# Two modulated mixers with top-k expert layers, then a three-branch block

A Trainium2 kernel in Tile, and a series of changes to it. Each change is traced through the code, then its result is given.

The kernel keeps activations with channels on the partitions and runs `mixer_ab`, `peers`, `mixer_c`, `peers` and `block2` in turn. `gemm` loads a 1024-column weight block into `rawp`, `split` makes F32R halves `hi` and `lo` in `hlp` on the scalar and vector engines, and `acc3` adds three products per row block in a PSUM tile. PSUM is shared out as two `psA`, two `psB` and four `psF` slots of one bank each. Most of the modulation vectors `self.mod` are built by small steps queued in `self.side`, which `fill` pops between other work. Tile derives all waits from the reads and writes of tiles and gives each tile its slot at its first write.

## The inputs

The reference program's inputs, by name, type and shape:

~~~text
x: float32 [1, 256, 1024]
c: float32 [1, 1024]
ctx: float32 [1, 256, 1024]
c_ctx: float32 [1024]
w_mod: float32 [2, 1024, 6144]
b_mod: float32 [2, 6144]
ln_w: float32 [2, 2, 1024]
ln_b: float32 [2, 2, 1024]
ab_w_in: float32 [1, 1024, 2832]
ab_gate_b: float32 [1, 2, 2, 4]
ab_norm_w: float32 [1, 512]
ab_sink: float32 [1, 8]
ab_w_out: float32 [1, 1024, 1024]
gla_w_in: float32 [1, 1024, 3104]
gla_gate_up: float32 [1, 2, 16, 512]
gla_gate_b: float32 [1, 2, 512]
gla_norm_w: float32 [1, 1024]
gla_w_out: float32 [1, 1024, 1024]
peer_wq: float32 [2, 1024, 2048]
peer_keys: float32 [2, 8, 2, 128, 128]
peer_u: float32 [2, 16384, 1024]
peer_v: float32 [2, 16384, 1024]
norm_mix_g_2: float32 [1, 1024]
w_in_2: float32 [1, 1024, 10256]
b_gate_2: float32 [1, 3, 1024]
gmlp_ln_g_2: float32 [1, 1024]
gmlp_ln_b_2: float32 [1, 1024]
gmlp_w_s_2: float32 [1, 8, 128, 128]
gmlp_b_s_2: float32 [1, 8, 128]
lru_conv_w_2: float32 [1, 4, 1024]
lru_conv_b_2: float32 [1, 1024]
lru_w_r_2: float32 [1, 8, 128, 128]
lru_b_r_2: float32 [1, 1024]
lru_w_i_2: float32 [1, 8, 128, 128]
lru_b_i_2: float32 [1, 1024]
lru_lambda_2: float32 [1, 1024]
ssd_conv_w_2: float32 [1, 4, 2048]
ssd_conv_b_2: float32 [1, 2048]
ssd_dt_bias_2: float32 [1, 16]
ssd_a_log_2: float32 [1, 16]
ssd_d_2: float32 [1, 16]
ssd_norm_g_2: float32 [1, 1024]
w_branch_a_2: float32 [1, 1024, 1024]
w_branch_b_2: float32 [1, 1024, 1024]
w_branch_c_2: float32 [1, 1024, 1024]
w_out_2: float32 [1, 1024, 1024]
norm_mlp_g_2: float32 [1, 1024]
w_mlp_up_2: float32 [1, 1024, 4096]
w_mlp_down_2: float32 [1, 4096, 1024]
final_norm_g_2: float32 [1024]
~~~

## The kernel

This version passes the check below. Parts that the changes do not touch are left out, as marked.

~~~python
import math
from contextlib import ExitStack
import numpy as np
import concourse.bass as bass
import concourse.tile as tile
from concourse import mybir
F32 = mybir.dt.float32
F32R = mybir.dt.float32r
F16 = mybir.dt.float16
U32 = mybir.dt.uint32
I32 = mybir.dt.int32
AF = mybir.ActivationFunctionType
OP = mybir.AluOpType
PSUM = bass.MemoryType.PSUM
DRAM = bass.MemoryType.DRAM
D = 1024
S = 256
T2 = 512
ALPHA = 4.0 ** 0.25
BIG = 1e30
WSCALE = 2.0 ** 15
class Vecs:
    def __init__(self):
        self.cols, self.at, self.n = [], {}, 0
    def add(self, name, a):
        a = np.asarray(a)
        self.at[name] = (self.n, a.shape[1])
        self.cols.append(a)
        self.n += a.shape[1]
    def chan(self, name, v):
        self.add(name, np.asarray(v).reshape(-1, 128).T)
def units(w, kblocks=8):
    k, n = w.shape
    a = w.reshape(k // 1024, 8, 128, n // 128, 128)
    return a.transpose(3, 0, 2, 1, 4).reshape(-1, 128, 1024)
def wide(w):
    k, n = w.shape
    a = w.reshape(4, 2, 128, n // 512, 512)
    return a.transpose(3, 0, 2, 1, 4).reshape(-1, 128, 1024)
def spread(a, at, n=128):
    out = np.zeros((n,) + a.shape[1:], np.float32)
    out[at] = a
    return out
AB_AT = np.cumsum([0, 512, 512, 512, 512, 16, 512, 128, 128])
QA_ORDER = np.concatenate([np.r_[j * 64:(j + 1) * 64, (j + 4) * 64:(j + 5) * 64] for j in range(4)])
GATE_AT = np.concatenate([np.arange(4) + 64 * t + 32 * d for d in range(2) for t in range(2)])
DT_AT = np.arange(16)
LEVELS = (64, 32, 16, 8, 4, 2, 1)
LOW_AT = np.r_[0:16, 32:48]
IN2 = np.cumsum([0, 1024, 1024, 1024, 1024, 1024, 2048, 16, 3072])
CAND_ROWS = [16 // (p + 1) for p in range(16)]
CAND_OFF = np.concatenate([[0], np.cumsum(CAND_ROWS)])
def constants():
    c = Vecs()
    p = np.arange(128)
    lower = (p[:, None] > p[None, :]).astype(np.float32)
    c.add("ident", np.eye(128, dtype=np.float32))
    c.add("iota", np.tile(np.arange(128, dtype=np.float32), (128, 1)))
    c.add("ngt", lower * np.float32(-BIG))
    c.add("swap", np.eye(128, dtype=np.float32)[p ^ 1])
    c.add("gt", lower * np.float32(BIG))
    c.add("lt", lower.T * np.float32(BIG))
    c.add("nlt", lower.T * np.float32(-BIG))
    inv = np.float32(10000.0) ** (-np.arange(16, dtype=np.float32) / np.float32(16))
    pos = np.arange(S)
    ang = np.concatenate([(pos // 64).astype(np.float32)[:, None] * inv,
                          (pos % 64).astype(np.float32)[:, None] * inv], -1)
    dim = p % 64
    c.add("cos", np.cos(ang).T[dim // 2])
    c.add("sin", np.sin(ang).T[dim // 2] * np.where(dim % 2, 1, -1).astype(np.float32)[:, None])
    sel = np.zeros((128, 8, 128), np.float32)
    for d in range(2):
        for h in range(4):
            sel[32 * d + h, d * 4 + h] = 1
    c.add("sel", sel.reshape(128, 1024))
    lvl = [((p[:, None] // (2 * b) == p[None, :] // (2 * b)) & (p[:, None] // b != p[None, :] // b)) for b in LEVELS]
    c.add("lvl", np.stack(lvl, 1).astype(np.float32).reshape(128, -1))
    sel = np.zeros((128, 16, 128), np.float32)
    sel[np.arange(16), np.arange(16)] = 1
    c.add("sel16", sel.reshape(128, 2048))
    return c
def vectors(x):
    v = Vecs()
    for l in range(2):
        v.chan(f"b_mod{l}", x["b_mod"][l])
        for i in range(2):
            v.chan(f"ln_w{l}{i}", x["ln_w"][l, i])
            v.chan(f"ln_b{l}{i}", x["ln_b"][l, i])
    v.chan("ab_norm_w", x["ab_norm_w"][0])
    v.add("gate_b", spread(np.asarray(x["ab_gate_b"][0]).reshape(16, 1), GATE_AT))
    v.add("sink", np.broadcast_to(np.asarray(x["ab_sink"][0])[None, :], (128, 8)))
    for d in range(2):
        v.chan(f"gla_b{d}", x["gla_gate_b"][0, d])
    v.chan("gla_norm_w", x["gla_norm_w"][0])
    for n in ("norm_mix_g", "lru_conv_b", "lru_b_r", "lru_b_i", "lru_lambda", "ssd_conv_b", "ssd_norm_g", "norm_mlp_g",
              "b_gate"):
        v.chan(n, x[n + "_2"][0])
    for n in ("lru_conv_w", "ssd_conv_w"):
        for i in range(4):
            v.chan(f"{n}{i}", x[n + "_2"][0, i])
    v.chan("ssd_d", np.repeat(x["ssd_d_2"][0], 64))
    v.chan("final_norm_g", x["final_norm_g_2"])
    for n in ("ssd_dt_bias", "ssd_a_log"):
        v.add(n, spread(x[n + "_2"][0][:, None], DT_AT))
    return v
def layout(x):
    x = {k: np.asarray(v) for k, v in x.items()}
    f = {}
    chan = lambda a: a.T.reshape(8, 128, -1).transpose(1, 0, 2)
    f["xT"] = np.concatenate([chan(x["ctx"][0]), chan(x["x"][0])], -1)
    f["cvec"] = np.stack([x["c"][0].reshape(8, 128).T, x["c_ctx"].reshape(8, 128).T], -1)
    f["vec"] = np.concatenate(vectors(x).cols, 1)
    f["cst"] = np.concatenate(constants().cols, 1)
    f["w_mod"] = np.stack([units(x["w_mod"][l]) for l in range(2)])
    w = x["ab_w_in"][0]
    part = [w[:, a:b] for a, b in zip(AB_AT[:-1], AB_AT[1:])]
    f["ab_q"], f["ab_k"], f["ab_v"], f["ab_o"] = units(part[0]), units(part[1]), wide(part[2]), units(part[3])
    f["ab_g"] = units(spread(part[4].T, GATE_AT).T)
    f["ab_qa"], f["ab_ka"], f["ab_va"] = units(part[5][:, QA_ORDER]), units(part[6]), units(part[7])
    wo = x["ab_w_out"][0]
    f["wq"] = np.stack([units(x["peer_wq"][l]) for l in range(2)])
    f["keys"] = x["peer_keys"].reshape(2, 16, 128, 128).transpose(0, 3, 1, 2)
    f["u"] = x["peer_u"].reshape(2, 128, 128, 8, 128).transpose(0, 1, 4, 3, 2).reshape(2, 128, 128, 1024)
    f["v"] = x["peer_v"].reshape(2, 128, 128, 1024)
    f["ab_wo"] = units(np.concatenate([wo[:512], wo[512:][QA_ORDER]]))
    w = x["gla_w_in"][0]
    f["gla_q"], f["gla_k"], f["gla_v"] = units(w[:, :512]), units(w[:, 512:1024]), wide(w[:, 1024:2048])
    f["gla_g"] = units(w[:, 2048:3072])
    f["gla_low"] = units(spread(w[:, 3072:].T, LOW_AT).T)
    f["gla_up"] = spread(x["gla_gate_up"][0].reshape(32, 512), LOW_AT, 64)
    f["gla_wo"] = units(x["gla_w_out"][0])
    w = x["w_in_2"][0]
    part = [w[:, a:b] for a, b in zip(IN2[:-1], IN2[1:])]
    for n, a in zip(("u", "v", "xb", "gt", "z", "xbc", "dt", "gate"), part):
        f["in_" + n] = wide(a) if n == "v" else units(spread(a.T, DT_AT).T) if n == "dt" else units(a)
    f["gmlp_ln"] = np.stack([x["gmlp_ln_g_2"][0], x["gmlp_ln_b_2"][0]])
    f["gmlp_w"] = x["gmlp_w_s_2"][0].transpose(2, 0, 1)
    f["gmlp_b"] = x["gmlp_b_s_2"].reshape(1, 8, 128)
    f["lru_w"] = np.stack([x["lru_w_r_2"][0], x["lru_w_i_2"][0]]).transpose(2, 0, 1, 3)
    for n in ("a", "b", "c"):
        f["w_br_" + n] = units(x[f"w_branch_{n}_2"][0])
    f["w_out2"], f["w_up"], f["w_down"] = units(x["w_out_2"][0]), units(x["w_mlp_up_2"][0]), units(x["w_mlp_down_2"][0])
    return {k: np.ascontiguousarray(v) for k, v in f.items()}
class K:
    def __init__(self, ctx, tc, A, dbg=()):
        self.ctx, self.tc, self.nc, self.A, self.dbg = ctx, tc, tc.nc, A, dbg
        nc = self.nc
        pool = lambda name, bufs, **kw: ctx.enter_context(tc.tile_pool(name=name, bufs=bufs, **kw))
        self.keep = pool("keep", 1)
        self.rawp = pool("rawp", 4)
        self.hlp = pool("hlp", 2)
        self.sm = pool("sm", 2)
        self.psA = pool("psA", 2, space=PSUM)
        self.psB = pool("psB", 2, space=PSUM)
        self.psF = pool("psF", 4, space=PSUM)
        self.vecs, self.csts = vectors_at, constants_at
        self.vec = self.keep.tile([128, A["vec"].shape[1]], F32, name="vec")
        nc.scalar.dma_start(self.vec, A["vec"])
        n = constants_at["swap"][0]
        self.cst = self.keep.tile([128, n], F32, name="cst")
        nc.scalar.dma_start(self.cst, A["cst"][:, :n])
        self.ident = self.C("ident")
        self.ones = self.keep.tile([128, 128], F32, name="ones")
        nc.vector.memset(self.ones, 1.0)
        self.inv = self.keep.tile([128, 1], F32, name="inv")
        nc.vector.memset(self.inv, 1.0 / 1024)
        self.mh = self.keep.tile([128, 1], F32, name="mh")
        nc.vector.memset(self.mh, -0.5)
        self.dram = pool("dram", 1, space=DRAM)
        self.sres = [self.dram.tile([128, 4, 4, 128], F32, name=f"sres{i}") for i in range(4)]
        self.xres = self.dram.tile([128, 2, 8, 256], F32, name="xres")
    def V(self, name):
        a, n = self.vecs[name]
        return self.vec[:, a:a + n]
    def C(self, name):
        a, n = self.csts[name]
        if a >= constants_at["swap"][0]:
            a -= self.cst2_at
            return self.cst2[:, a:a + n]
        return self.cst[:, a:a + n]
    def mm(self, out, lhsT, rhs, start, stop, **kw):
        return self.nc.tensor.matmul(out, lhsT, rhs, start=start, stop=stop, **kw)
    def load(self, src):
        raw = self.rawp.tile([128, 1024], F32, name="raw")
        self.nc.sync.dma_start(raw, src)
        return raw
    def split(self, raw):
        hi = self.hlp.tile([128, 1024], F32R, name="hi")
        lo = self.hlp.tile([128, 1024], F32R, name="lo")
        self.nc.scalar.copy(hi, raw)
        self.nc.vector.tensor_tensor(lo, raw, hi.bitcast(F32), op=OP.subtract)
        return hi, lo
    def unit(self, src):
        hi, lo = self.split(self.load(src))
        return hi.rearrange("p (k m) -> p k m", k=8), lo.rearrange("p (k m) -> p k m", k=8)
    def acc3(self, out, a, b, start, stop, **kw):
        self.mm(out, a[0], b[0], start, False, **kw)
        self.mm(out, a[0], b[1], False, False, **kw)
        self.mm(out, a[1], b[0], False, stop, **kw)
    def gemm(self, ps, src, h, t0, t1, start=True, stop=True, m=128):
        hi, lo = self.unit(src)
        self.fill(self.fills)
        for k in range(8):
            self.acc3(ps, (hi[:, k, :m], lo[:, k, :m]), (h[0][:, k, t0:t1], h[1][:, k, t0:t1]),
                      start and k == 0, stop and k == 7)
    def gemm_nat(self, pss, srcs, h, t0):
        for u in range(4):
            raw = self.load(srcs[u])
            hi, lo = self.split(raw)
            hi = hi.rearrange("p (k n) -> p k n", k=2)
            lo = lo.rearrange("p (k n) -> p k n", k=2)
            for kk in range(2):
                k = 2 * u + kk
                for i, ps in enumerate(pss):
                    c = slice(t0 + i * 128, t0 + (i + 1) * 128)
                    self.acc3(ps, (h[0][:, k, c], h[1][:, k, c]), (hi[:, kk], lo[:, kk]), k == 0, k == 7)
    def pair(self, pool, name, T):
        return (pool.tile([128, 8, T], F32R, name=name + "_hi"), pool.tile([128, 8, T], F32R, name=name + "_lo"))
    def to_pair(self, pr, k, src, t=slice(None)):
        self.nc.scalar.copy(pr[0][:, k, t], src)
        self.nc.vector.tensor_tensor(pr[1][:, k, t], src, pr[0][:, k, t].bitcast(F32), op=OP.subtract)
    def pf(self, shape=(128, 512), name="pf"):
        return self.psF.tile(list(shape), F32, name=name, tag="f")
    def pa(self, shape=(128, 512), name="pa"):
        return self.psA.tile(list(shape), F32, name=name, tag="a")
    def pb(self, shape=(128, 512), name="pb"):
        return self.psB.tile(list(shape), F32, name=name, tag="b")
    def dump(self, name, ap):
        if name in self.dbg:
            self.nc.sync.dma_start(self.A[name], ap)
    def col_stat(self, ps, blk, k, K, nb, inv):
        for b in range(nb):
            self.mm(ps[:, b:b + 1], blk[:, b * 128:(b + 1) * 128], inv, k == 0 and b == 0, k == K - 1,
                    skip_group_check=True)
    def bcast(self, nat, nb, pool, ps):
        dg = pool.tile([128, nb, 128], F32, name="dg", tag="t2k", bufs=4)
        self.nc.vector.tensor_tensor(dg, self.ident[:, None, :].to_broadcast([128, nb, 128]),
                                     nat[:, :, None].to_broadcast([128, nb, 128]), op=OP.mult)
        self.mm(ps, self.ones, dg.rearrange("p b t -> p (b t)"), True, True)
    def rstd(self, ps, nb, eps):
        v = self.sm.tile([128, nb], F32, name="rs_v")
        o = self.sm.tile([128, nb], F32, name="rs_o")
        self.nc.vector.tensor_scalar(v, ps, float(eps), None, op0=OP.add)
        self.nc.gpsimd.tensor_tensor(o, v, self.mh.to_broadcast([128, nb]), op=OP.pow)
        return o
    def layernorm(self, r, T, w, b, pool, emit):
        nc, nb = self.nc, T // 128
        ps = self.pa((128, nb), "ln_m")
        for k in range(8):
            self.col_stat(ps, r[:, k], k, 8, nb, self.inv)
        mn = self.sm.tile([128, nb], F32, name="ln_mn")
        nc.vector.tensor_copy(mn, ps)
        mb = self.pb((128, T), "ln_mb")
        self.bcast(mn, nb, pool, mb)
        ps = self.pa((128, nb), "ln_v")
        for k in range(8):
            nc.vector.tensor_tensor(r[:, k], r[:, k], mb, op=OP.subtract)
            sq = pool.tile([128, T], F32, name="ln_sq", tag="t2k", bufs=4)
            nc.scalar.activation(sq, r[:, k], AF.Square)
            self.col_stat(ps, sq, k, 8, nb, self.inv)
        rs = self.rstd(ps, nb, 1e-5)
        rb = self.pb((128, T), "ln_rb")
        self.bcast(rs, nb, pool, rb)
        for k in range(8):
            nc.vector.tensor_tensor(r[:, k], r[:, k], rb, op=OP.mult)
            nc.scalar.activation(r[:, k], r[:, k], AF.Identity, bias=b[:, k:k + 1], scale=w[:, k:k + 1])
            emit(k)
    def silu_c(self):
        nc = self.nc
        self.sc = self.keep.tile([128, 8, 2], F32, name="silu_c")
        cv = self.sm.tile([128, 8, 2], F32, name="cv")
        nc.sync.dma_start(cv, self.A["cvec"])
        nc.scalar.activation(self.sc, cv, AF.Silu)
        self.mod = {}
        self.side = []
        self.fills = 0
    def mods(self, l, g):
        for s_ in self.mod_steps(l, g):
            s_()
    def fill(self, n=1):
        for _ in range(min(n, len(self.side))):
            self.side.pop(0)()
    def mod_steps(self, l, g):
        st = {}
        def part(i):
            if i == 0:
                st["ps"] = self.pa((128, 8, 2), "ps_mod")
            ps = st["ps"]
            w = self.load(self.A["w_mod"][l, g * 8 + i]).rearrange("p (k m) -> p k m", k=8)
            for k in range(8):
                self.mm(ps[:, i, :], w[:, k, :], self.sc[:, k, :], k == 0, k == 7)
            if i == 7:
                self.mod_end(l, g, ps)
        return [lambda i=i: part(i) for i in range(8)]
    def mod_end(self, l, g, ps):
        nc = self.nc
        m = self.keep.tile([128, 8, 2], F32, name=f"mod{l}{g}")
        nc.vector.tensor_tensor(m, ps, self.V(f"b_mod{l}")[:, g * 8:g * 8 + 8, None].to_broadcast([128, 8, 2]),
                                op=OP.add)
        if g in (1, 4):
            nc.vector.tensor_scalar(m, m, 1.0, None, op0=OP.add)
        self.mod[l, g] = m
    def modulate(self, out, src, l, g, k, T):
        sh, sc = self.mod[l, g], self.mod[l, g + 1]
        for a, j in (((0, 256), 1), ((256, 512), 0)):
            if T == 256:
                a = (0, 256)
                if j:
                    continue
            self.nc.vector.tensor_scalar(out[:, a[0]:a[1]], src[:, a[0]:a[1]], sc[:, k, j:j + 1], sh[:, k, j:j + 1],
                                         op0=OP.mult, op1=OP.add)
    def mixer_ab(self):
        nc, A = self.nc, self.A
        with ExitStack() as st:
            P = st.enter_context(self.tc.tile_pool(name="ab", bufs=1, reuse_waits="tile"))
            W = st.enter_context(self.tc.tile_pool(name="abw", bufs=2, reuse_waits="tile"))
            n0, n1, n2 = (constants_at[x][0] for x in ("swap", "sel", "lvl"))
            abc = P.tile([128, n2 - n0], F32, name="abc")
# ... lines 319 to 321 left out
            X = P.tile([128, 8, T2], F32, name="X")
# ... lines 323 to 327 left out
            for k in range(8):
                hm = W.tile([128, T2], F32, name="hm", tag="t2k", bufs=4)
# ... lines 330 to 334 left out
            self.fills = 1
            pg = self.pf()
            self.gemm(pg, A["ab_g"][0], h, 0, T2)
            li = P.tile([64, T2], F32, name="li")
            z = W.tile([64, T2], F32, name="gz", tag="t2k", bufs=4)
            e = W.tile([64, T2], F32, name="ge", tag="t2k", bufs=4)
            gb = self.V("gate_b")
            nc.scalar.activation(li, pg[0:64], AF.Identity, bias=gb[0:64], scale=1.0)
            gb2 = P.tile([64, 1], F32, name="gb2")
            nc.scalar.copy(gb2, gb[64:128])
            nc.scalar.activation(z, pg[64:128], AF.Identity, bias=gb2, scale=1.0)
            nc.scalar.activation(e, z, AF.Abs)
            nc.scalar.activation(e, e, AF.Exp, scale=-1.0)
            nc.scalar.activation(e, e, AF.Ln, bias=1.0)
            nc.vector.tensor_scalar(z, z, 0.0, None, op0=OP.min)
            nc.vector.tensor_tensor(z, z, e, op=OP.subtract)
            on = P.tile([64, T2], F32, name="on")
            nc.vector.memset(on, 1.0)
            F = P.tile([64, T2], F32, name="F")
            M = P.tile([64, T2], F32, name="M")
            for t_ in (F, M):
                nc.vector.memset(t_, 0.0)
            def scan(out, src, op):
                nc.vector.tensor_tensor_scan(out[0:4], on[0:4], src[0:4], 0.0, op0=OP.mult, op1=op)
                r = slice(32, 36)
                nc.vector.tensor_tensor_scan(out[r, 0:256][:, ::-1], on[r, 0:256], src[r, 0:256][:, ::-1], 0.0,
                                             op0=OP.mult, op1=op)
                nc.vector.tensor_tensor_scan(out[r, 256:512][:, ::-1], on[r, 0:256], src[r, 256:512][:, ::-1],
                                             out[r, 0:1], op0=OP.mult, op1=op)
# ... lines 364 to 373 left out
            aN = P.tile([128, 4, 64], F32, name="aN")
            nc.vector.tensor_copy(aN, pn[:, 0])
            emN = P.tile([128, 4, 64], F32, name="emN")
            nc.scalar.activation(emN, pn[:, 1], AF.Exp, scale=-1.0)
            qT = P.tile([128, 4, T2], F32, name="qT")
            kT = P.tile([128, 4, T2], F32, name="kT")
            va = P.tile([128, 4, 4, 129], F32, name="va")
            for i in range(4):
                ps = self.pf()
                self.gemm(ps, A["ab_q"][i], h, 0, T2)
                nc.scalar.copy(qT[:, i], ps)
                ps = self.pf()
                self.gemm(ps, A["ab_k"][i], h, 0, T2)
# ... lines 387 to 390 left out
            for b in range(4):
                nc.scalar.copy(va[:, b, :, 0:128], pv[b].rearrange("p (h e) -> p h e", h=4))
            self.dump("d_F", F)
            self.dump("d_M", M)
            hs = P.tile([128, 4, 512], F32, name="hs")
            for hd in range(4):
                Ss = []
                for sb in range(4):
                    t0 = 0 if sb < 2 else 256
                    ps = self.pf()
                    self.mm(ps[:, t0:], kT[:, hd, sb * 128:(sb + 1) * 128], qT[:, hd, t0:], True, True)
                    s_ = W.tile([128, T2], F32, name=f"Ss{sb}")
                    nc.scalar.copy(s_[:, t0:], ps[:, t0:])
                    Ss.append(s_)
                for d in range(2):
                    r = 32 * d + hd
                    pm = self.pb()
                    self.mm(pm, sel[0:64, d * 4 + hd, :], M, True, True)
                    bm = W.tile([128, 4, 128], F32, name="bm")
                    nc.vector.tensor_tensor(bm, pm.rearrange("p (b t) -> p b t", b=4),
                                            self.C("lt" if d else "gt")[:, None, :].to_broadcast([128, 4, 128]),
                                            op=OP.add)
                    Ws = []
                    for sb in range(4):
                        w_ = W.tile([128, 4, 128], F32, name=f"Ws{sb}")
                        bias = aN[:, sb, r:r + 1]
                        nc.scalar.activation(w_[:, sb], bm[:, sb], AF.Exp, bias=bias, scale=-1.0)
                        if d == 0:
                            runs = [(sb + 1, 4)] if sb < 3 else []
                        else:
                            runs = {0: [(2, 4)], 1: [(0, 1), (2, 4)], 2: [], 3: [(2, 3)]}[sb]
                        for b0, b1 in runs:
                            nc.scalar.activation(w_[:, b0:b1], pm.rearrange("p (b t) -> p b t", b=4)[:, b0:b1],
                                                 AF.Exp, bias=bias, scale=-1.0)
                        use = sorted([sb] + [b for r_ in runs for b in range(*r_)])
                        i = 0
                        while i < len(use):
                            j = i
                            while j + 1 < len(use) and use[j + 1] == use[j] + 1:
                                j += 1
                            c = slice(use[i], use[j] + 1)
                            nc.vector.tensor_tensor(w_[:, c], w_[:, c],
                                                    Ss[sb].rearrange("p (b t) -> p b t", b=4)[:, c], op=OP.mult)
                            i = j + 1
                        Ws.append((w_, use))
                    for half in range(2):
# ... lines 437 to 442 left out
                        den = self.sm.tile([128, 2, 1], F32, name="den")
# ... lines 444 to 454 left out
            qa = P.tile([128, 4, T2], F32, name="qa")
            ka = P.tile([128, T2], F32, name="ka")
            van = P.tile([128, 4, 128], F32, name="van")
            def rope(dst, raw):
                ps = self.pb((128, 256), "rope")
                self.mm(ps, self.C("swap"), raw[:, 256:512], True, True)
                t_ = W.tile([128, 256], F32, name="rp")
                nc.vector.tensor_tensor(t_, ps, self.C("sin"), op=OP.mult)
                nc.vector.tensor_tensor(dst[:, 256:512], raw[:, 256:512], self.C("cos"), op=OP.mult)
                nc.vector.tensor_tensor(dst[:, 256:512], dst[:, 256:512], t_, op=OP.add)
# ... lines 465 to 470 left out
            vaT = W.tile([128, T2], F32, name="vaT", tag="t2k", bufs=4)
            nc.scalar.copy(vaT, ps)
            pt = self.pb((128, 4, 128), "pt")
            for b in range(4):
                nc.tensor.transpose(pt[:, b], vaT[:, b * 128:(b + 1) * 128], self.ident)
            nc.scalar.copy(van, pt)
            for i in range(4):
                ps = self.pf()
                self.gemm(ps, A["ab_qa"][i], h, 0, T2)
                nc.scalar.activation(qa[:, i], ps, AF.Copy, scale=0.125)
                rope(qa[:, i], qa[:, i])
            oT = P.tile([128, 4, T2], F32, name="oT")
# ... lines 483 to 487 left out
            for i in range(4):
                po = self.pa((128, 4, 128), "po")
                for g in range(2):
                    hd = i + 4 * g
                    rows = slice(64 * g, 64 * g + 64)
                    for qb in range(4):
                        nk = 2 if qb < 2 else 4
                        ps = self.pf()
                        masked = qb >= 2
                        self.mm(ps[:, :nk * 128], qa[rows, i, qb * 128:(qb + 1) * 128], ka[rows, :nk * 128],
                                True, not masked, skip_group_check=True)
                        if qb == 2:
                            self.mm(ps[:, 384:512], self.ident, self.C("nlt"), False, True, skip_group_check=True)
                        if qb == 3:
                            self.mm(ps[:, 256:384], self.ident, self.C("ngt"), False, True, skip_group_check=True)
                        mx = self.sm.tile([128, 4], F32, name="mx")
                        sk = self.V("sink")[:, hd:hd + 1]
                        nc.vector.tensor_reduce(mx[:, 0:1], ps[:, :nk * 128], mybir.AxisListType.X, OP.max)
                        nc.vector.tensor_scalar(mx[:, 1:2], mx[:, 0:1], sk, -1.0, op0=OP.max, op1=OP.mult)
                        p_ = W.tile([128, T2], F32, name="p_", tag="t2k", bufs=4)
                        nc.scalar.activation(p_[:, :nk * 128], ps[:, :nk * 128], AF.Exp, bias=mx[:, 1:2],
                                             accum_out=mx[:, 2:3])
                        nc.scalar.activation(mx[:, 3:4], sk, AF.Exp, bias=mx[:, 1:2])
                        nc.vector.tensor_tensor(mx[:, 2:3], mx[:, 2:3], mx[:, 3:4], op=OP.add)
                        nc.vector.reciprocal(mx[:, 2:3], mx[:, 2:3])
                        dg = W.tile([128, 128], F32, name="adg")
                        nc.vector.tensor_scalar(dg, self.ident, mx[:, 2:3], None, op0=OP.mult)
                        pt = self.pb((128, 4, 128), "pt")
                        for b in range(nk):
                            self.mm(pt[:, b], p_[:, b * 128:(b + 1) * 128], dg, True, True)
                        pT = W.tile([128, 4, 128], F32, name="pT", tag="t2k", bufs=4)
                        nc.vector.tensor_copy(pT[:, :nk], pt[:, :nk])
                        for b in range(nk):
                            self.mm(po[rows, qb], van[:, b, rows], pT[:, b], b == 0, b == nk - 1,
                                    skip_group_check=True)
                at = W.tile([128, T2], F32, name="at", tag="t2k", bufs=4)
# ... lines 524 to 526 left out
            ss = self.sm.tile([128, 4, 4], F32, name="ss")
            junk = W.tile([128, 128], F32, name="junk")
# ... lines 529 to 537 left out
            for hd in range(4):
# ... lines 539 to 541 left out
                m_ = W.tile([128, T2], F32, name="m_", tag="t2k", bufs=4)
# ... lines 543 to 545 left out
            for k in range(8):
# ... lines 547 to 550 left out
                y = W.tile([128, T2], F32, name="y", tag="t2k", bufs=4)
# ... lines 552 to 557 left out
    def peers(self, l, blocks):
        nc, A, nb = self.nc, self.A, len(blocks)
        T = 256 * nb
        reuse = dict(reuse_waits="tile")
        with ExitStack() as st:
            pw = st.enter_context(self.tc.tile_pool(name="pw", bufs=1, **reuse))
            self.pw = pw
            R = [pw.tile([128, 4, 128], F16, name=f"R{i}") for i in range(2 * nb)]
            self.io16 = pw.tile([128, 128, 8], F16, name="io16")
            nc.vector.tensor_copy(self.io16, self.C("iota")[:, :, None].to_broadcast([128, 128, 8]))
            with self.tc.tile_pool(name="rl", bufs=1, **reuse) as rl:
                qT = rl.tile([128, 16, T], F32, name="pq")
                keys = rl.tile([128, 16, 128], F32, name="keys")
# ... lines 571 to 577 left out
                for i in range(16):
# ... lines 579 to 581 left out
                    if i % 4 == 3:
                        for t in range(2 * nb):
# ... lines 584 to 587 left out
                            s_ = pw.tile([128, 4, 128], F32, name="tk_s", tag="oj", bufs=2)
                            nc.scalar.copy(s_, ps)
                            nc.sync.dma_start(self.sres[t][:, i // 4], s_)
            gs = [st.enter_context(self.tc.tile_pool(name=f"gs{i}", bufs=1, **reuse)) for i in range(2)]
            new = lambda i: gs[i].tile([128, 64, 256], F32, name=f"gs{i}")
# ... lines 593 to 610 left out
    def h2_tile(self, new):
        if new:
            self.h2 = self.pair(self.pw, "h2", 256)
        return self.h2
# ... lines 615 to 626 left out
    def run_side(self, steps, n, main):
        steps = list(steps)
        done = 0
        for i in range(n):
            main(i)
            want = len(steps) * (i + 1) // n
            while done < want:
                steps[done]()
                done += 1
        while done < len(steps):
            steps[done]()
            done += 1
    def topk(self, P, t, R):
        nc = self.nc
        st = {}
        NEG = -3.0e38
        def first(g):
            if g == 0:
                st["top"] = P.tile([128, 8, 2, 16], F32, name="tk_top")
                st["ix"] = P.tile([128, 16, 16], U32, name="tk_ix")
            s_ = P.tile([128, 4, 128], F32, name="tk_s", tag="oj", bufs=2)
            nc.sync.dma_start(s_, self.sres[t][:, g])
            for i in range(4):
                x = 4 * g + i
                self.top16(s_[:, i], st["top"][:, x // 2, x % 2], st["ix"][:, x], NEG)
        def cands():
# ... lines 653 to 655 left out
            cand = P.tile([128, 8, 50], F32, name="tk_cand")
            cid = P.tile([128, 8, 50], F32, name="tk_cid")
# ... lines 658 to 668 left out
            st["best"] = P.tile([128, 8, 16], F32, name="tk_best")
            st["pos"] = P.tile([128, 8, 16], U32, name="tk_pos")
        def second(h):
            self.top16(st["cand"][:, h], st["best"][:, h], st["pos"][:, h], NEG)
            if h == 7:
                st["pos16"] = P.tile([128, 8, 2, 8], F16, name="tk_pos16")
                nc.vector.tensor_copy(st["pos16"].rearrange("p h a b -> p h (a b)"), st["pos"])
                st["eid"] = P.tile([128, 128], F32, name="tk_eid")
        def pick(h):
            eq = P.tile([128, 50, 2, 8], F16, name="tk_eq", tag="oj", bufs=2)
            nc.vector.tensor_tensor(eq, self.io16[:, :50, None, :].to_broadcast([128, 50, 2, 8]),
                                    st["pos16"][:, h, None].to_broadcast([128, 50, 2, 8]), op=OP.is_equal)
            pr = self.rawp.tile([128, 1024], F32, name="raw")[:, :800].rearrange("p (c s) -> p c s", s=16)
            nc.gpsimd.tensor_tensor(pr, eq.rearrange("p c a b -> p c (a b)"),
                                    st["cid"][:, h, :, None].to_broadcast([128, 50, 16]), op=OP.mult)
            nc.vector.tensor_reduce(st["eid"][:, h * 16:h * 16 + 16], pr.rearrange("p c s -> p s c"),
                                    mybir.AxisListType.X, OP.add)
        def finish():
            best = st["best"]
            w = P.tile([128, 8, 16], F32, name="tk_w")
            nc.vector.tensor_tensor(w, best, best[:, :, 0:1].to_broadcast([128, 8, 16]), op=OP.subtract)
            nc.scalar.activation(w, w, AF.Exp)
            sm = P.tile([128, 8], F32, name="tk_sm")
# ... lines 692 to 694 left out
            ei = P.tile([128, 2, 128], I32, name="tk_ei", tag="oi", bufs=2)
            ef = P.tile([128, 2, 128], F32, name="tk_ef", tag="oi", bufs=2)
# ... lines 697 to 713 left out
    def top16(self, s_, top, ix, neg):
        nc = self.nc
        nc.vector.max(top[:, 0:8], s_)
        nc.vector.max_index(ix[:, 0:8], top[:, 0:8], s_)
        nc.vector.match_replace(s_, top[:, 0:8], s_, neg)
        nc.vector.max(top[:, 8:16], s_)
        nc.vector.max_index(ix[:, 8:16], top[:, 8:16], s_)
    def peer_a(self, l, half, i, g):
        if i % 2 == 0:
            self.ps_a = self.pa((128, 2, 256))
        self.gemm(self.ps_a[:, i % 2], self.A["u"][l, half * 64 + i], self.h2, 0, 256)
        if i % 2:
            self.nc.scalar.activation(g[:, i - 1:i + 1], self.ps_a, AF.Gelu)
    def w_steps(self, R, half, g):
        return [lambda x=x: self.w_step(R, half, g, x) for x in range(32)]
    def w_step(self, R, half, g, x):
# ... lines 730 to 733 left out
        oj = self.pw.tile([128, 128, 8], F16, name="oj", bufs=2)
        oi = self.pw.tile([128, 64, 8], F16, name="oi", bufs=2)
        wi = [self.pw.tile([128, 64, 8], F16, name=f"wi{p}", bufs=2) for p in range(2)]
# ... lines 737 to 746 left out
    def peer_c(self, l, half, i, g, f):
# ... lines 748 to 751 left out
        gh = self.pw.tile([128, 256], F32R, name="gh", bufs=2)
        gl = self.pw.tile([128, 256], F32R, name="gl", bufs=2)
# ... lines 754 to 763 left out
    def peer_out(self, l, b, f, r):
# ... lines 765 to 767 left out
        def head():
            for q in range(2):
                xs.append(self.load(self.xres[:, b, 4 * q:4 * q + 4].rearrange("p k t -> p (k t)")))
        def turn(tb):
            if tb == 0:
                head()
            fn = self.rawp.tile([128, 1024], F32, name="raw")
# ... lines 775 to 788 left out
        def norm():
            self.layernorm(r, 256, self.V(f"ln_w{l}1"), self.V(f"ln_b{l}1"), RawPool(self.rawp), lambda k: None)
            nc.sync.dma_start(self.xres[:, b], r)
        return [lambda: turn(0), lambda: turn(1), norm]
    def mixer_c(self):
        nc, A = self.nc, self.A
        reuse = dict(reuse_waits="tile")
        with ExitStack() as st:
            P = st.enter_context(self.tc.tile_pool(name="gc", bufs=1, **reuse))
            W = st.enter_context(self.tc.tile_pool(name="gcw", bufs=2, **reuse))
            n = constants_at["lvl"][0]
            lvl = P.tile([128, 7, 128], F32, name="lvl")
            nc.scalar.dma_start(lvl.rearrange("p a b -> p (a b)"), A["cst"][:, n:n + 896])
            up = P.tile([64, 512], F32, name="up")
            nc.scalar.dma_start(up, A["gla_up"])
            X = P.tile([128, 8, 256], F32, name="X1")
            h = self.pair(P, "gh", T2)
            for b in range(2):
                for q in range(2):
                    if b:
                        raw = X[:, 4 * q:4 * q + 4]
                    else:
                        raw = self.rawp.tile([128, 1024], F32, name="raw").rearrange("p (k t) -> p k t", k=4)
                    nc.sync.dma_start(raw, self.xres[:, b, 4 * q:4 * q + 4])
                    for kk in range(4):
                        k = 4 * q + kk
                        hm = W.tile([128, 256], F32, name="hm1")
# ... lines 816 to 820 left out
            low = P.tile([64, T2], F32, name="low")
            nc.scalar.copy(low, ps)
            cum = P.tile([128, 2, 4, 256], F32, name="cum")
            rst = P.tile([128, 2, 4, 257], F32, name="rst")
            nc.vector.memset(rst[:, 0, :, 256:257], 0.0)
            nc.vector.memset(rst[:, 1, :, 0:1], 0.0)
            on = P.tile([128, 256], F32, name="on1")
            nc.vector.memset(on, 1.0)
            for d in range(2):
                for hd in range(4):
# ... lines 831 to 834 left out
                    e = W.tile([128, T2], F32, name="g_e")
                    z = W.tile([128, T2], F32, name="g_z")
# ... lines 837 to 847 left out
            qT = P.tile([128, 4, 256], F32, name="gqT")
            kT = P.tile([128, 4, T2], F32, name="gkT")
            vN = P.tile([128, 4, 1024], F32, name="gvN")
            gT = P.tile([128, 8, 256], F32, name="ggT")
# ... lines 852 to 867 left out
            St = P.tile([128, 2, 4, 256], F32, name="gS")
            for d in range(2):
                for hd in range(4):
                    kd = W.tile([128, 256], F32, name="g_kd")
# ... lines 872 to 876 left out
                    kn = W.tile([128, 2, 128], F32, name="g_kn")
# ... lines 878 to 882 left out
            sc = P.tile([128, 4, 2, 256], F32, name="gsc")
            kl = kT[:, :, 256:512]
            for lv in (0, 128) + LEVELS:
                if lv:
                    g = 128 // lv if lv < 128 else 1
                    ar = W.tile([128, 2, 4, 256], F32, name="g_ar", bufs=1)
                    v5 = lambda t_: t_.rearrange("p h (g x b) -> p (h g) x b", x=2, b=lv)
                    aq, ak, c0, c1 = v5(ar[:, 0]), v5(ar[:, 1]), v5(cum[:, 0]), v5(cum[:, 1])
                    G = 4 * 256 // (2 * lv)
# ... lines 892 to 917 left out
            oN = P.tile([128, 2, 1024], F32, name="goN")
            ss = self.sm.tile([128, 2, 4], F32, name="gss")
            qc = W.tile([128, 2, 4, 256], F32, name="g_ar", bufs=1)
# ... lines 921 to 923 left out
            for tb in range(2):
                t = slice(tb * 128, tb * 128 + 128)
                for hd in range(4):
# ... lines 927 to 933 left out
                    junk = W.tile([128, 256], F32, name="g_kd")
# ... lines 935 to 941 left out
            for k in range(8):
# ... lines 943 to 945 left out
                m_ = W.tile([128, 256], F32, name="hm1")
# ... lines 947 to 949 left out
            for k in range(8):
                ps = self.pf((128, 256))
                self.gemm(ps, A["gla_wo"][k], cat, 0, 256)
                y = W.tile([128, 256], F32, name="hm1")
# ... lines 954 to 957 left out
    def rms(self, X, g, emit):
        nc = self.nc
        R = RawPool(self.rawp)
        ps = self.pa((128, 2))
        for k in range(8):
            sq = R.tile([128, 256], F32)
# ... lines 964 to 968 left out
        for k in range(8):
            o = self.t2.tile([128, 256], F32, name="mg")
            nc.vector.scalar_tensor_tensor(o, X[:, k], g[:, k:k + 1], rb, op0=OP.mult, op1=OP.mult)
            emit(k, o)
    def softplus(self, pool, z, sign, shape):
        nc = self.nc
        e = pool.tile(shape, F32, name="sp_e")
        o = pool.tile(shape, F32, name="sp_o")
        nc.scalar.activation(e, z, AF.Abs)
        nc.scalar.activation(e, e, AF.Exp, scale=-1.0)
        nc.scalar.activation(e, e, AF.Ln, bias=1.0)
        nc.vector.tensor_scalar(o, z, float(sign), 0.0, op0=OP.mult, op1=OP.max)
        nc.vector.tensor_tensor(o, o, e, op=OP.add)
        return o
    def conv(self, dst, src, w, b, k):
        nc = self.nc
        wk = [self.V(f"{w}{i}")[:, k:k + 1] for i in range(4)]
        nc.vector.tensor_scalar(dst, src[:, 0:256], wk[0], self.V(b)[:, k:k + 1], op0=OP.mult, op1=OP.add)
        for i in range(1, 4):
            nc.vector.scalar_tensor_tensor(dst, src[:, i:i + 256], wk[i], dst, op0=OP.mult, op1=OP.add)
    def block2(self):
        nc, A = self.nc, self.A
        reuse = dict(reuse_waits="tile")
        with ExitStack() as st:
            Q = st.enter_context(self.tc.tile_pool(name="b2", bufs=1, **reuse))
            self.t2 = st.enter_context(self.tc.tile_pool(name="b2t", bufs=2, **reuse))
            X = Q.tile([128, 8, 256], F32, name="X2")
# ... lines 996 to 999 left out
            with ExitStack() as yt:
                YP = yt.enter_context(self.tc.tile_pool(name="b2y", bufs=1, **reuse))
                ys = {n: self.pair(YP, "y" + n, 256) for n in "abc"}
                with self.tc.tile_pool(name="b2m", bufs=1, **reuse) as P:
                    self.branches(P, hn, ys)
                GP = yt.enter_context(self.tc.tile_pool(name="b2g", bufs=1, **reuse))
                gate = GP.tile([128, 24, 256], F32, name="gates")
# ... lines 1007 to 1011 left out
                for k in range(8):
                    m = self.t2.tile([128, 256], F32, name="mg")
                    for j, n in enumerate("abc"):
# ... lines 1015 to 1018 left out
                        else:
                            t_ = self.t2.tile([128, 256], F32, name="mt")
# ... lines 1021 to 1029 left out
            with self.tc.tile_pool(name="b2u", bufs=1, **reuse) as P:
                ups = [self.pair(P, f"up{c}", 256) for c in range(4)]
                for i in range(32):
                    ps = self.pf((128, 256))
                    self.gemm(ps, A["w_up"][i], hn, 0, 256)
                    r = self.t2.tile([128, 256], F32, name="mg")
                    u = self.t2.tile([128, 256], F32, name="mt")
# ... lines 1037 to 1045 left out
    def branches(self, P, hn, ys):
        nc, A, t2 = self.nc, self.A, self.t2
        uT = P.tile([128, 8, 256], F32, name="uT")
        vN = P.tile([128, 2, 1024], F32, name="vN")
# ... lines 1050 to 1054 left out
        gb = P.tile([128, 2, 1024], F32, name="gb")
        for i in range(2):
            nc.sync.dma_start(gb[:, i], A["gmlp_ln"][i:i + 1].to_broadcast([128, 1024]))
        wS = P.tile([128, 8, 128], F32, name="wS")
        nc.sync.dma_start(wS, A["gmlp_w"])
        bS = P.tile([1, 8, 128], F32, name="bS")
        nc.sync.dma_start(bS, A["gmlp_b"])
        cz = P.tile([128, 128], F32, name="cz")
        nc.vector.tensor_scalar(cz, self.C("ngt"), 0.0, None, op0=OP.is_equal)
        nc.vector.tensor_tensor(wS, wS, cz[:, None, :].to_broadcast([128, 8, 128]), op=OP.mult)
        for b in range(2):
            stt = self.sm.tile([128, 2, 6], F32, name="bn_s")
            mv = self.sm.tile([128, 2], F32, name="bn_m")
# ... lines 1068 to 1078 left out
        for g in range(8):
# ... lines 1080 to 1083 left out
            y = t2.tile([128, 256], F32, name="mg")
# ... lines 1085 to 1088 left out
        for k in range(8):
            ps = self.pf((128, 256))
            self.gemm(ps, A["in_xb"][k], hn, 0, 256)
            xp = t2.tile([128, 259], F32, name="xp")
            nc.vector.memset(xp[:, 0:3], 0.0)
            nc.scalar.copy(xp[:, 3:259], ps)
            xb, rr, ii, gt = (t2.tile([128, 256], F32, name=n) for n in ("xb", "rr", "ii", "gt"))
            lw = t2.tile([128, 2, 128], F32, name="lw")
# ... lines 1097 to 1102 left out
            th, r1 = rr, t2.tile([128, 256], F32, name="r1")
# ... lines 1104 to 1106 left out
            a = t2.tile([128, 256], F32, name="la")
# ... lines 1108 to 1113 left out
            hl = t2.tile([128, 256], F32, name="hl")
# ... lines 1115 to 1122 left out
        dz = P.tile([16, 256], F32, name="dz")
        nc.scalar.activation(dz, ps, AF.Identity, bias=self.V("ssd_dt_bias")[0:16])
        dt = self.softplus(P, dz, 1.0, [16, 256])
        na = self.sm.tile([16, 1], F32, name="na")
        nc.scalar.activation(na, self.V("ssd_a_log")[0:16], AF.Exp)
        nc.vector.tensor_scalar(dz, dt, na, -1.0, op0=OP.mult, op1=OP.mult)
        on = P.tile([16, 256], F32, name="on2")
        nc.vector.memset(on, 1.0)
        acs = P.tile([16, 256], F32, name="acs")
# ... lines 1132 to 1136 left out
        nac = P.tile([128, 2, 16], F32, name="nac")
        nc.scalar.activation(nac, pt[:, 0], AF.Copy, scale=-1.0)
        dtN = P.tile([128, 2, 16], F32, name="dtN")
        nc.scalar.copy(dtN, pt[:, 1])
        xs = P.tile([128, 16, 256], F32, name="xs")
        for k in range(16):
            ps = self.pf((128, 256))
            self.gemm(ps, A["in_xbc"][k], hn, 0, 256)
            xp = t2.tile([128, 259], F32, name="xp")
# ... lines 1146 to 1149 left out
        zT = P.tile([128, 8, 256], F32, name="zT")
# ... lines 1151 to 1164 left out
        sel = P.tile([16, 16, 128], F32, name="sel16", tag="gb")
        nc.sync.dma_start(sel.rearrange("p a b -> p (a b)"), A["cst"][0:16, n:n + 2048])
        yT = uT
        for g in range(4):
# ... lines 1169 to 1171 left out
            cb = t2.tile([128, 2, 256], F32, name="cb")
            nc.scalar.copy(cb[:, 0], pc[:, 0])
            nc.scalar.copy(cb[:, 1, 128:], pc[:, 1, 128:])
            for j in range(2):
                py = self.pf((128, 256))
                for e in range(2):
# ... lines 1178 to 1180 left out
                    bm = t2.tile([128, 2, 128], F32, name="sbm")
                    nc.vector.tensor_tensor(bm, pm, self.C("ngt")[:, None, :].to_broadcast([128, 2, 128]), op=OP.add)
                    dc = t2.tile([128, 2, 256], F32, name="sdc")
# ... lines 1184 to 1195 left out
        iv = self.keep.tile([128, 1], F32, name="inv256")
        nc.vector.memset(iv, 1.0 / 256)
        ps = self.pa((128, 4, 2))
        for k in range(8):
            sq = t2.tile([128, 256], F32, name="mt")
# ... lines 1201 to 1205 left out
        for g in range(4):
            rb = self.pb((128, 256))
            self.bcast(rs[:, 2 * g:2 * g + 2], 2, RawPool(self.rawp), rb)
            for k in (2 * g, 2 * g + 1):
                y = t2.tile([128, 256], F32, name="mg")
# ... lines 1211 to 1213 left out
class RawPool:
    def __init__(self, pool):
        self.pool = pool
    def tile(self, shape, dt, name=None, **kw):
        t_ = self.pool.tile([128, 1024], F32, name="raw")
        n = int(np.prod(shape[1:]))
        v = t_[:, :n]
        return v.rearrange("p (a b) -> p a b", a=shape[1]) if len(shape) == 3 else v
def body(tc, A):
    with ExitStack() as ctx:
        k = K(ctx, tc, A)
        k.silu_c()
        k.mixer_ab()
        k.fills = 0
        k.peers(0, [0, 1])
        k.mixer_c()
        k.peers(1, [1])
        k.block2()
constants_at = constants().at
vectors_at = None
def kernel(**inputs):
# ... lines 1235 to 1241 left out
    A = {n: nc.dram_tensor(f"in_{n}_dram", a.shape, mybir.dt.from_np(a.dtype), kind="ExternalInput").ap()
         for n, a in arrays.items()}
    A["out"] = nc.dram_tensor("out_0_dram", (128, 8, 256), F32, kind="ExternalOutput").ap()
# ... lines 1245 to 1249 left out
~~~

## The check

Each version is built for the chip and then run in the instruction-level simulator with its race detector on. The run must end, and the outputs must be finite and agree with the reference within bounds. A version can fail by a data race (a PSUM bank conflict among them), a semaphore race, a deadlock, NaN or inf, wrong values, a read of memory that it has not written, or a refusal by the build. The simulator fills memory that was never written with NaN and refuses most reads of bytes that still belong to an earlier tile. Tile gives a tile its slot at its first write; tiles of one tag take their slots in the order in which the code first writes them, while other ready work may be reordered; a deadlock over slots is found when the kernel is built.

## Change 1, to the kernel above

~~~diff
--- before.py
+++ after.py
@@ -111,7 +111,7 @@
     f["cvec"] = np.stack([x["c"][0].reshape(8, 128).T, x["c_ctx"].reshape(8, 128).T], -1)
     f["vec"] = np.concatenate(vectors(x).cols, 1)
     f["cst"] = np.concatenate(constants().cols, 1)
-    f["w_mod"] = np.stack([units(x["w_mod"][l]) for l in range(2)])
+    f["w_mod"] = np.stack([wide(x["w_mod"][l]) for l in range(2)])
     w = x["ab_w_in"][0]
     part = [w[:, a:b] for a, b in zip(AB_AT[:-1], AB_AT[1:])]
     f["ab_q"], f["ab_k"], f["ab_v"], f["ab_o"] = units(part[0]), units(part[1]), wide(part[2]), units(part[3])
@@ -267,10 +267,12 @@
             emit(k)
     def silu_c(self):
         nc = self.nc
-        self.sc = self.keep.tile([128, 8, 2], F32, name="silu_c")
+        self.sc = self.keep.tile([128, 8, 4], F32R, name="silu_c")
         cv = self.sm.tile([128, 8, 2], F32, name="cv")
         nc.sync.dma_start(cv, self.A["cvec"])
-        nc.scalar.activation(self.sc, cv, AF.Silu)
+        nc.scalar.activation(cv, cv, AF.Silu)
+        nc.vector.tensor_copy(self.sc[:, :, 0:2], cv)
+        nc.vector.tensor_tensor(self.sc[:, :, 2:4], cv, self.sc[:, :, 0:2].bitcast(F32), op=OP.subtract)
         self.mod = {}
         self.side = []
         self.fills = 0
@@ -281,25 +283,30 @@
         for _ in range(min(n, len(self.side))):
             self.side.pop(0)()
     def mod_steps(self, l, g):
-        st = {}
-        def part(i):
-            if i == 0:
-                st["ps"] = self.pa((128, 8, 2), "ps_mod")
-            ps = st["ps"]
-            w = self.load(self.A["w_mod"][l, g * 8 + i]).rearrange("p (k m) -> p k m", k=8)
-            for k in range(8):
-                self.mm(ps[:, i, :], w[:, k, :], self.sc[:, k, :], k == 0, k == 7)
-            if i == 7:
-                self.mod_end(l, g, ps)
-        return [lambda i=i: part(i) for i in range(8)]
-    def mod_end(self, l, g, ps):
         nc = self.nc
-        m = self.keep.tile([128, 8, 2], F32, name=f"mod{l}{g}")
-        nc.vector.tensor_tensor(m, ps, self.V(f"b_mod{l}")[:, g * 8:g * 8 + 8, None].to_broadcast([128, 8, 2]),
-                                op=OP.add)
-        if g in (1, 4):
-            nc.vector.tensor_scalar(m, m, 1.0, None, op0=OP.add)
-        self.mod[l, g] = m
+        def part(c):
+            if c == 0:
+                self.mod[l, g] = self.keep.tile([128, 8, 2], F32, name=f"mod{l}{g}")
+            ps = self.pa((4, 512), "ps_mod")
+            for u in range(4):
+                hi, lo = self.split(self.load(self.A["w_mod"][l, g * 8 + c * 4 + u]))
+                for kk in range(2):
+                    k = 2 * u + kk
+                    col = slice(kk * 512, kk * 512 + 512)
+                    self.mm(ps, self.sc[:, k, :], hi[:, col], k == 0, False, skip_group_check=True)
+                    self.mm(ps[0:2], self.sc[:, k, 0:2], lo[:, col], False, k == 7, skip_group_check=True)
+            row = self.sm.tile([4, 512], F32, name="mod_row")
+            nc.scalar.copy(row, ps)
+            pt = self.pa((128, 4, 4), "pt_mod")
+            for b in range(4):
+                nc.tensor.transpose(pt[:, b], row[:, b * 128:(b + 1) * 128], self.ident[0:4, 0:4])
+            m = self.mod[l, g][:, c * 4:c * 4 + 4]
+            low = self.sm.tile([128, 4, 2], F32, name="mod_low")
+            nc.scalar.activation(low, pt[:, :, 2:4], AF.Copy, bias=1.0 if g in (1, 4) else 0.0)
+            nc.vector.tensor_tensor(m, low, pt[:, :, 0:2], op=OP.add)
+            bm = self.V(f"b_mod{l}")[:, g * 8 + c * 4:g * 8 + c * 4 + 4]
+            nc.vector.tensor_tensor(m, m, bm[:, :, None].to_broadcast([128, 4, 2]), op=OP.add)
+        return [lambda c=c: part(c) for c in range(2)]
     def modulate(self, out, src, l, g, k, T):
         sh, sc = self.mod[l, g], self.mod[l, g + 1]
         for a, j in (((0, 256), 1), ((256, 512), 0)):
@@ -332,7 +339,7 @@
             self.side = self.mod_steps(0, 2)
             for l, g in ((0, 3), (0, 4), (0, 5), (1, 0), (1, 1), (1, 2), (1, 3), (1, 4), (1, 5)):
                 self.side += self.mod_steps(l, g)
-            self.fills = 1
+            self.fills = 0
             pg = self.pf()
             self.gemm(pg, A["ab_g"][0], h, 0, T2)
             li = P.tile([64, T2], F32, name="li")
@@ -403,6 +410,7 @@
                     nc.scalar.copy(s_[:, t0:], ps[:, t0:])
                     Ss.append(s_)
                 for d in range(2):
+                    self.fill(1)
                     r = 32 * d + hd
                     pm = self.pb()
                     self.mm(pm, sel[0:64, d * 4 + hd, :], M, True, True)
@@ -492,6 +500,8 @@
                     rows = slice(64 * g, 64 * g + 64)
                     for qb in range(4):
                         nk = 2 if qb < 2 else 4
+                        if qb % 2:
+                            self.fill(1)
                         ps = self.pf()
                         masked = qb >= 2
                         self.mm(ps[:, :nk * 128], qa[rows, i, qb * 128:(qb + 1) * 128], ka[rows, :nk * 128],
~~~

The modulation vectors are now computed with the split `silu_c` as the stationary operand over `wide` weights, in two steps per group issued from the two attention loops instead of from `gemm`. Two things are to be checked: whether `ps_mod` and `pt_mod` always obtain `psA` slots beside a live `po`, and whether every `self.mod` entry is complete before `modulate` or another reader uses it.

`psA` has `bufs=2`, and every `self.pa` tile carries the tag `a`. In the second attention loop `po` is first written at `qb` 0, ahead of the first `fill` at `qb` 1, and keeps one slot for the whole turn of `i`. Inside a step `pt_mod` is first written by a `transpose` that reads `row`, and `nc.scalar.copy(row, ps)`, which writes `row`, is the last access to `ps_mod`. The two can therefore use the other slot in succession. The readers of `pt_mod`, into `low` and `m`, stand inside the step and need nothing from `po`.

`self.side` holds ten groups of two steps, 20 in all. The head loop calls `self.fill(1)` 4 × 2 = 8 times and the second loop 4 × 2 × 2 = 16 times. The 24 calls empty the list before that loop ends, and the first two finish group (0, 2).

Each step writes its own half, `c * 4:c * 4 + 4`, from blocks `g * 8 + c * 4 + u`, which is where `wide` puts chunk `2g + c`. The code after that loop reads complete entries. Groups (0, 0) and (0, 1) are not queued; `mods` runs the steps of a group at once.

Verdict: it passes the check.

Result: the version passed the check.

## Change 2, on top of change 1

This one passes the check and is taken as given; some later changes start from it.

~~~diff
--- before.py
+++ after.py
@@ -148,7 +148,7 @@
         pool = lambda name, bufs, **kw: ctx.enter_context(tc.tile_pool(name=name, bufs=bufs, **kw))
         self.keep = pool("keep", 1)
         self.rawp = pool("rawp", 4)
-        self.hlp = pool("hlp", 2)
+        self.hlp = pool("hlp", 3)
         self.sm = pool("sm", 2)
         self.psA = pool("psA", 2, space=PSUM)
         self.psB = pool("psB", 2, space=PSUM)
~~~

## Change 3, on top of change 2

~~~diff
--- before.py
+++ after.py
@@ -111,7 +111,7 @@
     f["cvec"] = np.stack([x["c"][0].reshape(8, 128).T, x["c_ctx"].reshape(8, 128).T], -1)
     f["vec"] = np.concatenate(vectors(x).cols, 1)
     f["cst"] = np.concatenate(constants().cols, 1)
-    f["w_mod"] = np.stack([wide(x["w_mod"][l]) for l in range(2)])
+    f["w_mod"] = np.stack([units(x["w_mod"][l]) for l in range(2)])
     w = x["ab_w_in"][0]
     part = [w[:, a:b] for a, b in zip(AB_AT[:-1], AB_AT[1:])]
     f["ab_q"], f["ab_k"], f["ab_v"], f["ab_o"] = units(part[0]), units(part[1]), wide(part[2]), units(part[3])
~~~

The host-side layout of `w_mod` is built with `units` instead of `wide`, and the device code stays as it was. Two things are to be checked: whether the 512-column slices `hi[:, col]` and `lo[:, col]` hold the rows of block `k` for the columns of chunk `c`, and whether the array's shape fits the index `g * 8 + c * 4 + u`.

`part` multiplies `self.sc[:, k, :]`, with `k = 2 * u + kk`, by `hi[:, col]`, where `col` starts at `kk * 512`. It needs there row block `k` over the 512 output columns of chunk `c`. `units` stores column `k * 128 + m` as row block `k` of one 128-wide output block. The slice at `kk * 512` thus holds four row blocks, `4kk` to `4kk + 3`, each for the same 128 outputs.

Take position `q * 128 + m` of `ps`. It should sum row block `2u + kk` for output block `q` of the chunk. It receives row block `4kk + q` for output block `u`. Both agree only for `q` 0 with `u` 0 and `kk` 0, and `q` 3 with `u` 3 and `kk` 1. So two of the four column blocks have one right term of eight, and the other two have none.

The index raises nothing: `units` gives 48 blocks of [128, 1024] per layer, and `g * 8 + c * 4 + u` runs from 0 to 47. Every write is in range and ordered, and each modulation vector is finite and wrong.

Verdict: it gives wrong values.

Result: the version gave wrong values.

~~~text
output 0 (1, 256, 1024): relative error 1.235e+00 (under 2e-2 is asked for); farthest at (0, 217, 497): -2.734682083129883 for 4.210155487060547
~~~

## Change 4, on top of change 2

~~~diff
--- before.py
+++ after.py
@@ -339,7 +339,7 @@
             self.side = self.mod_steps(0, 2)
             for l, g in ((0, 3), (0, 4), (0, 5), (1, 0), (1, 1), (1, 2), (1, 3), (1, 4), (1, 5)):
                 self.side += self.mod_steps(l, g)
-            self.fills = 0
+            self.fills = 1
             pg = self.pf()
             self.gemm(pg, A["ab_g"][0], h, 0, T2)
             li = P.tile([64, T2], F32, name="li")
~~~

Setting `self.fills` to 1 makes each `gemm` in `mixer_ab` also issue one whole modulation step between its `unit` call and its matmuls. Two things are to be checked: whether the four `split` calls of `part` can obtain `hlp` slots while the `hi` and `lo` of `gemm` await `acc3`, and whether `ps_mod` and `pt_mod` obtain `psA` slots at every such point.

`gemm` runs `self.unit(src)`, then `self.fill(self.fills)`, then `acc3`, so its pair holds one of the three `hlp` slots of each tag during a step. The step makes four pairs. Each is read by four matmuls into `ps_mod`, placed before the next `split`, and those need only `self.sc` and `ps_mod`. Pairs 0 and 1 fit the two free slots; pairs 2 and 3 can follow once the matmuls of 0 and 1 are done. The `acc3` matmuls write `pg` or `ps` from `psF`, so neither side waits for the other in a circle.

In a step, `nc.scalar.copy(row, ps)` is the last access to `ps_mod`, and the transposes that first write `pt_mod` read `row`. One `psA` slot is enough to carry a step through.

There are 20 steps. The `gemm` calls for `ab_g`, `ab_q` and `ab_k` pop 1 + 4 + 4 = 9, the head loop pops 8, and the four for `ab_qa` are enough for whatever the left-out lines before them leave of the last 3. `self.side` is empty before the first `po` exists, so no step competes with it, and every group is complete earlier than in the version it starts from.

Verdict: it passes the check.

Result: the version passed the check.

## Change 5, to the kernel above

~~~diff
--- before.py
+++ after.py
@@ -111,7 +111,7 @@
     f["cvec"] = np.stack([x["c"][0].reshape(8, 128).T, x["c_ctx"].reshape(8, 128).T], -1)
     f["vec"] = np.concatenate(vectors(x).cols, 1)
     f["cst"] = np.concatenate(constants().cols, 1)
-    f["w_mod"] = np.stack([units(x["w_mod"][l]) for l in range(2)])
+    f["w_mod"] = np.stack([wide(x["w_mod"][l]) for l in range(2)])
     w = x["ab_w_in"][0]
     part = [w[:, a:b] for a, b in zip(AB_AT[:-1], AB_AT[1:])]
     f["ab_q"], f["ab_k"], f["ab_v"], f["ab_o"] = units(part[0]), units(part[1]), wide(part[2]), units(part[3])
@@ -148,7 +148,7 @@
         pool = lambda name, bufs, **kw: ctx.enter_context(tc.tile_pool(name=name, bufs=bufs, **kw))
         self.keep = pool("keep", 1)
         self.rawp = pool("rawp", 4)
-        self.hlp = pool("hlp", 2)
+        self.hlp = pool("hlp", 3)
         self.sm = pool("sm", 2)
         self.psA = pool("psA", 2, space=PSUM)
         self.psB = pool("psB", 2, space=PSUM)
@@ -267,10 +267,12 @@
             emit(k)
     def silu_c(self):
         nc = self.nc
-        self.sc = self.keep.tile([128, 8, 2], F32, name="silu_c")
+        self.sc = self.keep.tile([128, 8, 4], F32R, name="silu_c")
         cv = self.sm.tile([128, 8, 2], F32, name="cv")
         nc.sync.dma_start(cv, self.A["cvec"])
-        nc.scalar.activation(self.sc, cv, AF.Silu)
+        nc.scalar.activation(cv, cv, AF.Silu)
+        nc.vector.tensor_copy(self.sc[:, :, 0:2], cv)
+        nc.vector.tensor_tensor(self.sc[:, :, 2:4], cv, self.sc[:, :, 0:2].bitcast(F32), op=OP.subtract)
         self.mod = {}
         self.side = []
         self.fills = 0
@@ -281,25 +283,33 @@
         for _ in range(min(n, len(self.side))):
             self.side.pop(0)()
     def mod_steps(self, l, g):
+        nc = self.nc
         st = {}
-        def part(i):
-            if i == 0:
-                st["ps"] = self.pa((128, 8, 2), "ps_mod")
+        def part(c, u):
+            if c == 0 and u == 0:
+                self.mod[l, g] = self.keep.tile([128, 8, 2], F32, name=f"mod{l}{g}")
+            if u == 0:
+                st["ps"] = self.pf((4, 512), "ps_mod")
             ps = st["ps"]
-            w = self.load(self.A["w_mod"][l, g * 8 + i]).rearrange("p (k m) -> p k m", k=8)
-            for k in range(8):
-                self.mm(ps[:, i, :], w[:, k, :], self.sc[:, k, :], k == 0, k == 7)
-            if i == 7:
-                self.mod_end(l, g, ps)
-        return [lambda i=i: part(i) for i in range(8)]
-    def mod_end(self, l, g, ps):
-        nc = self.nc
-        m = self.keep.tile([128, 8, 2], F32, name=f"mod{l}{g}")
-        nc.vector.tensor_tensor(m, ps, self.V(f"b_mod{l}")[:, g * 8:g * 8 + 8, None].to_broadcast([128, 8, 2]),
-                                op=OP.add)
-        if g in (1, 4):
-            nc.vector.tensor_scalar(m, m, 1.0, None, op0=OP.add)
-        self.mod[l, g] = m
+            hi, lo = self.split(self.load(self.A["w_mod"][l, g * 8 + c * 4 + u]))
+            for kk in range(2):
+                k = 2 * u + kk
+                col = slice(kk * 512, kk * 512 + 512)
+                self.mm(ps, self.sc[:, k, :], hi[:, col], k == 0, False, skip_group_check=True)
+                self.mm(ps[0:2], self.sc[:, k, 0:2], lo[:, col], False, k == 7, skip_group_check=True)
+            if u == 3:
+                row = self.sm.tile([4, 512], F32, name="mod_row")
+                nc.scalar.copy(row, ps)
+                pt = self.pf((128, 4, 4), "pt_mod")
+                for b in range(4):
+                    nc.tensor.transpose(pt[:, b], row[:, b * 128:(b + 1) * 128], self.ident[0:4, 0:4])
+                m = self.mod[l, g][:, c * 4:c * 4 + 4]
+                low = self.sm.tile([128, 4, 2], F32, name="mod_low")
+                nc.scalar.activation(low, pt[:, :, 2:4], AF.Copy, bias=1.0 if g in (1, 4) else 0.0)
+                nc.vector.tensor_tensor(m, low, pt[:, :, 0:2], op=OP.add)
+                bm = self.V(f"b_mod{l}")[:, g * 8 + c * 4:g * 8 + c * 4 + 4]
+                nc.vector.tensor_tensor(m, m, bm[:, :, None].to_broadcast([128, 4, 2]), op=OP.add)
+        return [lambda c=c, u=u: part(c, u) for c in range(2) for u in range(4)]
     def modulate(self, out, src, l, g, k, T):
         sh, sc = self.mod[l, g], self.mod[l, g + 1]
         for a, j in (((0, 256), 1), ((256, 512), 0)):
@@ -403,6 +413,7 @@
                     nc.scalar.copy(s_[:, t0:], ps[:, t0:])
                     Ss.append(s_)
                 for d in range(2):
+                    self.fill(2)
                     r = 32 * d + hd
                     pm = self.pb()
                     self.mm(pm, sel[0:64, d * 4 + hd, :], M, True, True)
@@ -492,6 +503,7 @@
                     rows = slice(64 * g, 64 * g + 64)
                     for qb in range(4):
                         nk = 2 if qb < 2 else 4
+                        self.fill(1)
                         ps = self.pf()
                         masked = qb >= 2
                         self.mm(ps[:, :nk * 128], qa[rows, i, qb * 128:(qb + 1) * 128], ka[rows, :nk * 128],
~~~

The modulation moves to `wide` weights with a split `silu_c`, in eight steps per group that accumulate in a `psF` tile, with a third `hlp` buffer and extra `fill` calls; `self.fills` stays 1. Two things are to be checked: whether `psF` has slots for all of `pv` in `gemm_nat` whatever `ps_mod` is then open, and whether `ps_mod` keeps its partial sums between steps.

`psF` has four slots, and `gemm_nat` writes all four `pv` tiles at its first `kk`, then keeps adding to them until `k == 7`. Ahead of it, `self.fills` at 1 lets the `gemm` calls for `ab_g`, `ab_q` and `ab_k` pop 1 + 4 + 4 = 9 steps. Eight finish group (0, 2). The ninth is `u` 0 of (0, 3): it opens `ps_mod` in `psF`, which stays open until the copy at `u == 3`. Those three steps come from `self.fill(2)` in the head loop, after `gemm_nat`.

So three `pv` tiles take the free slots and the fourth waits for `ps_mod`. Each `hi` of `gemm_nat` is also read by the matmuls of that fourth tile, so the pairs of its blocks 0, 1 and 2 keep all three `hlp` slots. Its block 3 finds none, and the first three `pv` cannot finish. Step `u` 1 needs a `hi` too, first written behind block 3's, so `ps_mod` never closes. That is the circle.

The partial sums are not at risk: `ps_mod` owns its bank, and only `k == 0` sets `start`. The build finds no order.

Verdict: it deadlocks.

Result: the version deadlocked.

~~~text
DeadlockException: Deadlock detected!
Tile Ws0_1140 (needed by I-1141, InstActivation from kernel.py::428) is waiting for a slot of tag 'Ws0' (without tag= or offset=, a tile's tag is its name) of pool 'abw' (bufs=2); all of that tag's slots are held by Ws0_1059, Ws0_984.
Tile Ws1_1144 (needed by I-1145, InstActivation from kernel.py::428) is waiting for a slot of tag 'Ws1' (without tag= or offset=, a tile's tag is its name) of pool 'abw' (bufs=2); all of that tag's slots are held by Ws1_1064, Ws1_988.
Tile Ws2_1148 (needed by I-1149, InstActivation from kernel.py::428) is waiting for a slot of tag 'Ws2' (without tag= or offset=, a tile's tag is its name) of pool 'abw' (bufs=2); all of that tag's slots are held by Ws2_1069, Ws2_992.
[cut]
~~~

## Change 6, on top of change 2

~~~diff
--- before.py
+++ after.py
@@ -339,7 +339,7 @@
             self.side = self.mod_steps(0, 2)
             for l, g in ((0, 3), (0, 4), (0, 5), (1, 0), (1, 1), (1, 2), (1, 3), (1, 4), (1, 5)):
                 self.side += self.mod_steps(l, g)
-            self.fills = 0
+            self.fills = 1
             pg = self.pf()
             self.gemm(pg, A["ab_g"][0], h, 0, T2)
             li = P.tile([64, T2], F32, name="li")
@@ -410,7 +410,7 @@
                     nc.scalar.copy(s_[:, t0:], ps[:, t0:])
                     Ss.append(s_)
                 for d in range(2):
-                    self.fill(1)
+                    self.fill(2)
                     r = 32 * d + hd
                     pm = self.pb()
                     self.mm(pm, sel[0:64, d * 4 + hd, :], M, True, True)
@@ -500,8 +500,7 @@
                     rows = slice(64 * g, 64 * g + 64)
                     for qb in range(4):
                         nk = 2 if qb < 2 else 4
-                        if qb % 2:
-                            self.fill(1)
+                        self.fill(1)
                         ps = self.pf()
                         masked = qb >= 2
                         self.mm(ps[:, :nk * 128], qa[rows, i, qb * 128:(qb + 1) * 128], ka[rows, :nk * 128],
~~~

Modulation steps are issued more often: one in each `gemm` of `mixer_ab`, two per direction in the head loop and one per `qb`. Two things are to be checked: whether `part` can obtain `hlp` slots for its four `split` calls while the `hi` and `lo` of `gemm` await `acc3`, and whether `ps_mod` and `pt_mod` of consecutive steps obtain `psA` slots beside its other users.

`gemm` makes its pair, calls `self.fill(self.fills)` and only then issues `acc3`, so one of three `hlp` slots per tag is taken while a step runs there. Of the four pairs in the step, two find free slots. Each pair is released by four matmuls that read `self.sc` and write `ps_mod`, none of which depends on `acc3`, so pairs 2 and 3 get slots in turn. `self.fill(2)` and the `fill` per `qb` stand outside `gemm`, with no pair pending around them.

Two steps of one `self.fill(2)` write tag `a` in the order `ps_mod`, `pt_mod`, `ps_mod`, `pt_mod`. `nc.scalar.copy(row, ps)` ends each `ps_mod` before its `pt_mod` begins, and `low` and `m` end each `pt_mod` within its own step. The second `ps_mod` can take one slot while the first `pt_mod` is read in the other, and `mod_row` and `mod_low` have two buffers each.

The `gemm` calls for `ab_g`, `ab_q` and `ab_k` pop 9 of 20 steps, and six turns of `d` pop the remaining 11. The list is empty before any `po`, so the calls per `qb` pop nothing.

Verdict: it passes the check.

Result: the version passed the check.
